# A change to a kernel

A Trainium2 kernel in raw Bass. Each change is traced through the code before it is run; then its result is given, and at the end why.

## The inputs

From the reference program:

~~~python
D_MODEL = 1024
BATCH = 1
SEQ = 1024
DEPTH = 2
CHUNK = 64
N_META = 16
S5_WIDTH = D_MODEL // 2
S5_GROUP = 16
S5_GROUPS = S5_WIDTH // S5_GROUP
S5_STATE = 64
S5_DT_MIN = 1e-3
S5_DT_MAX = 1e-1
DA_HEADS = 4
DA_HEAD_DIM = 64
DA_WIDTH = DA_HEADS * 2 * DA_HEAD_DIM
Q_BLOCK = 128
D_RNN = 1280
LRU_BLOCKS = 10
LRU_BLOCK_W = D_RNN // LRU_BLOCKS
CONV_WIDTH = 4
LRU_C = 8.0
N_GROUPS = 4
EXPERTS_PER_GROUP = 8
N_EXPERTS = N_GROUPS * EXPERTS_PER_GROUP
TOP_K_FINE = 2
D_EXPERT = 512
EXPERT_BLOCK = 128
ALPHA = (2 * DEPTH) ** 0.25
BETA = (8 * DEPTH) ** -0.25
LN_EPS = 1e-5
NEG_INF = -1e30
kernel_name = "hybrid_s5_diffattn_rglru_hmoe_block"
F32 = jnp.float32
~~~

The reference program's inputs, by name, type and shape:

~~~text
x: float32 [1, 1024, 1024]
meta: float32 [16, 1024]
l0_ln1_g: float32 [1024]
l0_ln1_b: float32 [1024]
l0_w_in: float32 [1024, 2048]
l0_s5_lambda_re: float32 [32, 64]
l0_s5_lambda_im: float32 [32, 64]
l0_s5_log_dt: float32 [32]
l0_s5_b_re: float32 [32, 64, 16]
l0_s5_b_im: float32 [32, 64, 16]
l0_s5_c_re: float32 [32, 16, 64]
l0_s5_c_im: float32 [32, 16, 64]
l0_s5_d: float32 [512]
l0_s5_w_glu: float32 [512, 512]
l0_s5_b_glu: float32 [512]
l0_da_lq1: float32 [64]
l0_da_lk1: float32 [64]
l0_da_lq2: float32 [64]
l0_da_lk2: float32 [64]
l0_da_subln_g: float32 [128]
l0_w_out: float32 [1024, 1024]
l0_ln2_g: float32 [1024]
l0_ln2_b: float32 [1024]
l0_moe_w_coarse: float32 [1024, 4]
l0_moe_b_coarse: float32 [4]
l0_moe_w_fine: float32 [4, 1024, 8]
l0_moe_b_fine: float32 [4, 8]
l0_moe_w_gate: float32 [32, 1024, 512]
l0_moe_w_up: float32 [32, 1024, 512]
l0_moe_w_down: float32 [32, 512, 1024]
l1_ln1_g: float32 [1024]
l1_ln1_b: float32 [1024]
l1_w_in: float32 [1024, 2560]
l1_conv_w: float32 [4, 1280]
l1_conv_b: float32 [1280]
l1_lru_w_a: float32 [10, 128, 128]
l1_lru_b_a: float32 [1280]
l1_lru_w_x: float32 [10, 128, 128]
l1_lru_b_x: float32 [1280]
l1_lru_lambda: float32 [1280]
l1_w_out: float32 [1280, 1024]
l1_ln2_g: float32 [1024]
l1_ln2_b: float32 [1024]
l1_moe_w_coarse: float32 [1024, 4]
l1_moe_b_coarse: float32 [4]
l1_moe_w_fine: float32 [4, 1024, 8]
l1_moe_b_fine: float32 [4, 8]
l1_moe_w_gate: float32 [32, 1024, 512]
l1_moe_w_up: float32 [32, 1024, 512]
l1_moe_w_down: float32 [32, 512, 1024]
~~~

## The kernel

This version passes the check below. Parts that the changes do not touch are left out, as marked.

~~~python
from contextlib import ExitStack
import numpy as np
import concourse.bass as bass
from concourse import mybir
P = 128
F32 = mybir.dt.float32
I32 = mybir.dt.int32
U32 = mybir.dt.uint32
ALU = mybir.AluOpType
ACT = mybir.ActivationFunctionType
AX_X = mybir.AxisListType.X
ds = bass.ds
D = 1024
KD = D // P
N_META = 16
SEQ = 1024
T = N_META + SEQ
TILES = [(0, N_META)] + [(N_META + P * i, P) for i in range(SEQ // P)]
NT = len(TILES)
# ... lines 20 to 25 left out
HEADS = 4
# ... lines 27 to 30 left out
NWIN = T // WIN
# ... lines 32 to 44 left out
        self.nc, self.at = nc, start
    def __call__(self, name, shape, dt=F32):
        self.at = (self.at + 31) // 32 * 32
# ... lines 48 to 51 left out
class Order:
    def __init__(self, eng, sem):
        self.eng, self.sem, self.base, self.k = eng, sem, 0, 0
    def __call__(self, ins, wait=True):
        self.k += 1
        ins.then_inc(self.sem, 1)
        if wait:
            self.wait()
    def wait(self):
        self.eng.wait_ge(self.sem, self.base + self.k)
    def enter(self, i, per):
        self.outer, self.per = self.base + self.k, per
        self.base, self.k = self.outer + i * per, 0
    def leave(self, count):
        assert self.k == self.per, (self.k, self.per)
        self.base, self.k = self.outer + count * self.per, 0
def bc(ap, n):
    return ap.unsqueeze(2).to_broadcast([ap.shape[0], ap.shape[1], n])
def make_constants(nc, K):
    made = K.sem("identity_made")
# ... lines 72 to 79 left out
def s5_prepare(nc, K, A):
    at = Place(nc, K.free_zt)
    small = {n: at("s5_" + n, [S5_PAIRS]) for n in (
        "lre", "lim", "dt", "lr", "xr", "ph", "n", "r", "rc", "ai", "ar", "nr", "den", "a", "b", "fr", "fi")}
    S = lambda n: small[n][:]
# ... lines 85 to 89 left out
    zeroed, loaded = K.sem("s5_zeroed"), K.sem("s5_loaded")
    dve_order, act_done = K.sem("s5p_dve_order"), K.sem("s5p_act_done")
    pe_done, ready = K.sem("s5p_pe_done"), K.sem("s5p_ready")
    asked = K.sem("s5p_asked")
    N_LOADS = 5 + 2 + 16
    with nc.psum_tensor("s5p_ps", [P, 4, 512], F32) as ps, nc.Block() as block:
# ... lines 96 to 116 left out
        def _(dve):
            do = Order(dve, dve_order)
            tt, tsc = dve.tensor_tensor, dve.tensor_scalar
            dve.wait_ge(loaded, 16 * N_LOADS)
            do(tsc(S("lr"), S("lre"), -1e-4, None, ALU.min))
            dve.wait_ge(act_done, 1)
            do(tt(S("xr"), S("lr"), S("dt"), ALU.mult), wait=False)
            do(tt(S("ph"), S("lim"), S("dt"), ALU.mult))
            do(tsc(S("n"), S("ph"), 1.0 / TWO_PI, ROUND_MAGIC, ALU.mult, ALU.add))
            do(tsc(S("n"), S("n"), -ROUND_MAGIC, None, ALU.add))
            do(dve.scalar_tensor_tensor(out=S("r"), in0=S("n"), scalar=-PI_HI, in1=S("ph"), op0=ALU.mult, op1=ALU.add))
            do(dve.scalar_tensor_tensor(out=S("r"), in0=S("n"), scalar=-PI_MID, in1=S("r"), op0=ALU.mult, op1=ALU.add))
            do(dve.scalar_tensor_tensor(out=S("r"), in0=S("n"), scalar=-PI_LO, in1=S("r"), op0=ALU.mult, op1=ALU.add))
            do(tsc(S("r"), S("r"), 3.1415925, -3.1415925, ALU.min, ALU.max))
            do(tsc(S("rc"), S("r"), -1.0, None, ALU.mult))
            do(tt(S("rc"), S("rc"), S("r"), ALU.min))
            do(tsc(S("rc"), S("rc"), TWO_PI / 4, None, ALU.add), wait=False)
# ... lines 134 to 138 left out
            do(tt(S("ar"), K.mag[:], c1, ALU.mult), wait=False)
            do(tt(S("ai"), K.mag[:], s1, ALU.mult))
            do(tsc(S("nr"), S("ar"), -1.0, None, ALU.add), wait=False)
            do(tt(S("a"), S("lr"), S("lr"), ALU.mult), wait=False)
            do(tt(S("b"), S("lim"), S("lim"), ALU.mult))
            do(tt(S("den"), S("a"), S("b"), ALU.add))
            do(dve.reciprocal(S("den"), S("den")), wait=False)
            do(tt(S("a"), S("nr"), S("lr"), ALU.mult), wait=False)
            do(tt(S("b"), S("ai"), S("lim"), ALU.mult))
            do(tt(S("fr"), S("a"), S("b"), ALU.add))
            do(tt(S("a"), S("ai"), S("lr"), ALU.mult), wait=False)
            do(tt(S("b"), S("nr"), S("lim"), ALU.mult), wait=False)
            do(tt(S("fr"), S("fr"), S("den"), ALU.mult))
            do(tt(S("fi"), S("a"), S("b"), ALU.subtract))
            do(tt(S("fi"), S("fi"), S("den"), ALU.mult))
            fr, fi = bc(S("fr"), 16), bc(S("fi"), 16)
# ... lines 155 to 159 left out
            for g in range(2):
                rows = slice(64 * g, 64 * g + 64)
# ... lines 162 to 186 left out
            for s in range(4):
                rows = slice(32 * s, 32 * s + 32)
# ... lines 189 to 193 left out
        def _(act):
            act.wait_ge(loaded, 16 * N_LOADS)
            act.activation(S("dt"), S("dt"), ACT.Exp).then_inc(act_done, 1)
            act.wait_ge(dve_order, 3)
            act.activation(K.mag[:], S("xr"), ACT.Exp).then_inc(act_done, 1)
            act.wait_ge(dve_order, 12)
            act.wait_ge(asked, 2)
            act.activation(K.cs[:, :, 1], S("rc"), ACT.Sin).then_inc(act_done, 1)
            act.activation(K.sn[:, :, 1], S("r"), ACT.Sin).then_inc(act_done, 1)
        @block.tensor
        def _(pe):
            pe.wait_ge(ready, 1)
            for c, src in enumerate((bd_re, bd_im)):
# ... lines 207 to 209 left out
            for c, src in enumerate((c_re, c_im)):
# ... lines 211 to 213 left out
def s5_and_projections(nc, K, A):
    at = Place(nc, K.free_loop)
# ... lines 216 to 226 left out
    yT, zT = K.yT, K.zT
    sem = lambda n: K.sem("s5_" + n)
    w_loaded, rows_loaded, rows_used, hT_ready = [sem(f"w_loaded{c}") for c in range(4)], sem("rows_loaded"), sem("rows_used"), sem("hT_ready")
    u_ready, u_copied, bu_ready, bu_used = sem("u_ready"), sem("u_copied"), sem("bu_ready"), sem("bu_used")
    z_ready, z_copied, g_ready, h_ready = sem("z_ready"), sem("z_copied"), sem("g_ready"), sem("h_ready")
    y_ready, y_used, dve_order, pool_order = sem("y_ready"), sem("y_used"), sem("dve_order"), sem("pool_order")
    x, meta, w = A["x"].rearrange("a b d -> (a b) d"), A["meta"], A["l0_w_in"].rearrange("(k p) c -> p k c", p=P)
    with ExitStack() as ctx:
        psum = lambda n: ctx.enter_context(nc.psum_tensor(n, [P, 512], F32))
# ... lines 236 to 240 left out
        block = ctx.enter_context(nc.Block())
        @block.sync
        def _(sp):
            sp.dma_start(rows_sb[0:N_META, :], meta).then_inc(rows_loaded, 16)
            sp.dma_start(rows_sb[N_META:WIN, :], x[0:WIN - N_META, :]).then_inc(rows_loaded, 16)
            for c in range(4):
                sp.dma_start(w_in[:, :, 512 * c:512 * c + 512], w[:, :, 512 * c:512 * c + 512]).then_inc(w_loaded[c], 16)
            with sp.Fori(1, NWIN) as i:
                sp.wait_ge(rows_used, i)
                sp.dma_start(rows_sb[0:WIN, :], x[ds(i * WIN - N_META, WIN), :]).then_inc(rows_loaded, 16)
# ... lines 251 to 295 left out
        def _(pe):
            pe_window(pe, 0, True)
            with pe.Fori(1, NWIN) as i:
# ... lines 299 to 301 left out
        def act_window(act, w):
            col = ds(w * WIN, WIN)
            act.wait_ge(rows_used, w + 1)
            for i in range(2):
                act.copy(hT[:, 4 * i:4 * i + 4, :], v4(p_z[i])).then_inc(hT_ready, 1)
            act.wait_ge(u_ready, w + 1)
            act.copy(uW[:], v4(p_u)).then_inc(u_copied, 1)
            act.copy(yT[:, :, col], v4(p_u)).then_inc(u_copied, 1)
            for q in range(4):
                act.wait_ge(z_ready, 4 * w + q + 1)
                act.copy(zT[:, 3 * q:3 * q + 3, col], p_z[q % 2][:, 0:3 * WIN].rearrange("p (j w) -> p j w", j=3)).then_inc(z_copied, 1)
        @block.scalar
        def _(act):
            with act.Fori(0, NWIN) as i:
                act_window(act, i)
        def y_add(dve, step, q, w):
            dve.wait_ge(y_ready, step + 1)
            f = (q - 2) % 4
            cols = yT[:, f, ds((w if q >= 2 else w - 1) * WIN, WIN)]
# ... lines 321 to 359 left out
        def _(dve):
            do = Order(dve, dve_order)
# ... lines 362 to 364 left out
            with dve.Fori(1, NWIN) as i:
                do.enter(i - 1, per)
                dve_window(dve, do, i, False)
                do.leave(NWIN - 1)
# ... lines 369 to 389 left out
        def _(pool):
# ... lines 391 to 393 left out
            with pool.Fori(1, NWIN) as i:
                do.enter(i - 1, per)
                pool_window(pool, do, i, False)
                do.leave(NWIN - 1)
def s5_gate(nc, K, A):
    at = Place(nc, K.free_loop)
    gT, w_glu, b_glu, gate = at("glu_g", [4, T]), at("w_glu", [4, S5W]), at("b_glu", [4]), at("glu_gate", [2, T])
    sem = lambda n: K.sem("glu_" + n)
    loaded, gelu_done, lin_ready, gate_ready, out_done = sem("loaded"), sem("gelu_done"), sem("lin_ready"), sem("gate_ready"), sem("out_done")
    yT = K.yT
    with nc.psum_tensor("p_glu", [P, 2, 3, 512], F32) as ps, nc.Block() as block:
        @block.sync
        def _(sp):
            sp.dma_start(w_glu[:], A["l0_s5_w_glu"].rearrange("(k p) c -> p k c", p=P)).then_inc(loaded, 16)
            with nc.allow_non_contiguous_dma(reason="a bias by partition"):
                sp.dma_start(b_glu[:], A["l0_s5_b_glu"].rearrange("(t p) -> p t", p=P)).then_inc(loaded, 16)
        @block.scalar
        def _(act):
            for k in range(4):
                act.activation(gT[:, k, :], yT[:, k, :], ACT.Gelu_apprx_tanh).then_inc(gelu_done, 1)
            act.wait_ge(loaded, 32)
            for f in range(4):
                act.wait_ge(lin_ready, f + 1)
                if f >= 2:
                    act.wait_ge(out_done, f - 1)
                for j, (o, n) in enumerate(CHUNKS):
                    act.activation(gate[:, f % 2, o:o + n], ps[:, f % 2, j, 0:n], ACT.Sigmoid, bias=b_glu[:, f:f + 1]).then_inc(gate_ready, 1)
        @block.tensor
        def _(pe):
            pe.wait_ge(loaded, 32)
            pe.wait_ge(gelu_done, 4)
            for f in range(4):
                if f >= 2:
                    pe.wait_ge(gate_ready, 3 * (f - 1))
                for j, (o, n) in enumerate(CHUNKS):
                    for k in range(4):
                        last = pe.matmul(ps[:, f % 2, j, 0:n], w_glu[:, k, P * f:P * f + P], gT[:, k, o:o + n], start=k == 0, stop=k == 3)
                last.then_inc(lin_ready, 1)
        @block.vector
        def _(dve):
            for f in range(4):
                dve.wait_ge(gate_ready, 3 * (f + 1))
                dve.tensor_tensor(yT[:, f, :], gT[:, f, :], gate[:, f % 2, :], ALU.mult).then_inc(out_done, 1)
            dve.wait_ge(out_done, 4)
def attention(nc, K, A):
# ... lines 439 to 455 stand in the diff
    (loaded, hide_made, lam_ready, staged, s_ready, nb_ready, exp_done, w_ready, tp_ready, tp_copied, o_ready, o_copied,
     dve_order, lexp_done, tp_clear, met) = map(sem, (
        "loaded", "hide_made", "lam_ready", "staged", "s_ready", "nb_ready", "exp_done", "w_ready", "tp_ready",
        "tp_copied", "o_ready", "o_copied", "dve_order", "lexp_done", "tp_clear", "met"))
# ... lines 460 to 469 stand in the diff
        def _(sp):
            with nc.allow_non_contiguous_dma(reason="small parameters"):
                for i, n in enumerate(("lq1", "lk1", "lq2", "lk2")):
                    sp.dma_start(lq[i][:], A["l0_da_" + n].rearrange("(a d) -> a d", a=1).to_broadcast([P, HEAD_DIM])).then_inc(loaded, 16)
                sp.dma_start(g[:], A["l0_da_subln_g"].rearrange("(p a) -> p a", a=1)).then_inc(loaded, 16)
        @block.gpsimd
        def _(pool):
            pool.memset(hide[:], 0.0).then_inc(hide_made, 1)
            pool.memset(ones[:], 1.0).then_inc(hide_made, 1)
            pool.wait_ge(hide_made, 2)
# ... lines 480 to 491 stand in the diff
                    pe.sem_inc(met, 1)
# ... lines 493 to 514 stand in the diff
                    k0, kk = TILES[kt]
                    last = pe.transpose(tp[0:kk, kt % 4, 0:m], w[0:m, k0:k0 + kk], K.ident[0:m, 0:m])
                last.then_inc(tp_ready, 1)
            pe.wait_ge(tp_copied, 1 + hd * TPH + tp_at(qi) + GRP[qi])
            pe.wait_ge(o_copied, 1 + hd * NT + qi)
            if qi == 0:
                pe.sem_inc(met, 1)
            for kt in range(qi + 1):
                kk = TILES[kt][1]
                last = pe.matmul(po[0:m, 0:P], wT[0:kk, kt, 0:m], v_rows[0:kk, kt, :], start=kt == 0, stop=kt == qi)
            last.then_inc(o_ready, 1)
        @block.tensor
# ... lines 527 to 559 stand in the diff
        def _(act):
            act.sem_inc(tp_copied, 1)
# ... lines 562 to 591 stand in the diff
            dve.wait_ge(tp_ready, 1 + hd * TPH + tp_at(qi))
            dve.scalar_tensor_tensor(out=w[0:m, 0:n], in0=prob[0][0:m, 0:n], scalar=r[0:m, 0:1], in1=prob[1][0:m, 0:n],
                                     op0=ALU.mult, op1=ALU.add).then_inc(w_ready, 1)
        def out_copy(dve, hd, qi):
            m = TILES[qi][1]
            dve.wait_ge(o_ready, hd * NT + qi + 1)
            dve.tensor_copy(o_sb[0:m, qi, ds(hd * P, P)], po[0:m, 0:P]).then_inc(o_copied, 1)
        @block.vector
        def _(dve):
# ... lines 601 to 607 stand in the diff
            dve.wait_ge(lam_ready, 1)
            dve.tensor_tensor_reduce(prod[:], lq[2][:], lq[3][:], 1.0, 0.0, ALU.mult, ALU.add, ldot[:, 1:2]).then_inc(lam_ready, 1)
# ... lines 610 to 629 stand in the diff
        order2 = sem("dve_order2")
        @block.vector
# ... lines 632 to 639 stand in the diff
            ov = o_sb[:].rearrange("p i (h e) -> p (i h) e", h=HEADS)
            for i in range(NT):
                v = ov[:, HEADS * i:HEADS * i + HEADS, :]
                dve.tensor_tensor(v, v, bc(rs[:, HEADS * i:HEADS * i + HEADS], P), ALU.mult).then_inc(on_ready, 1)
            dve.wait_ge(on_ready, NT)
        @block.scalar
        def _(act):
            act.wait_ge(ms_ready, 1)
            act.activation(rs[:], ss[:], ACT.Sqrt).then_inc(sd_ready, 1)
            act.wait_ge(order2, 1)
            for i in range(NT):
                q0, m = TILES[i]
                act.wait_ge(oT_ready, i + 1)
                act.mul(K.daT[:, :, q0:q0 + m], ps[:, i % 2, :, 0:m], g[:, 0:1]).then_inc(oT_copied, 1)
        @block.tensor
        def _(pe):
            for i in range(NT):
                q0, m = TILES[i]
                pe.wait_ge(on_ready, i + 1)
                if i >= 2:
                    pe.wait_ge(oT_copied, i - 1)
                for h in range(HEADS):
                    last = pe.transpose(ps[:, i % 2, h, 0:m], o_sb[0:m, i, P * h:P * h + P], K.ident[0:m, 0:m])
                last.then_inc(oT_ready, 1)
def load_rows(eng, buf, source, i, sem):
    m = TILES[i][1]
    eng.dma_start(buf[0:m, :], source(i)).then_inc(sem, 16)
class Norm:
    def __init__(self, nc, K, name, at):
        self.K, self.nc = K, nc
        self.st, self.mv, self.ve, self.sd, self.rs = (at(f"{name}_{n}", [w]) for n, w in (
            ("stats", 12), ("mean_var", 2), ("var_eps", 1), ("dev", 1), ("rec_dev", 1)))
        self.gain, self.bias = at(name + "_gain", [D]), at(name + "_bias", [D])
        self.var_ready, self.dev_ready, self.xn_ready, self.gained, self.h_ready, self.params = (
            K.sem(f"{name}_{n}") for n in ("var_ready", "dev_ready", "xn_ready", "gained", "h_ready", "params"))
    def load(self, sp, gain, bias):
        for t, src in ((self.gain, gain), (self.bias, bias)):
# ... lines 677 to 692 left out
    def pool(self, pool, i):
# ... lines 694 to 700 left out
        pool.tensor_tensor(z, z, self.bias[0:m, :], ALU.add).then_inc(self.h_ready, 1)
def project_and_norm(nc, K, A, layer, slices, w_out, w_name, at, residual):
    L = f"l{layer}"
# ... lines 704 to 707 left out
    sem = lambda n: K.sem(f"{L}_out_{n}")
    w_loaded, r_loaded, res_loaded = sem("w_loaded"), sem("r_loaded"), [sem("res_loaded0"), sem("res_loaded1")]
    o_ready, z_done, order, turned, hT_ready, lg_ready, lg_done, stored = map(sem, (
        "o_ready", "z_done", "order", "turned", "hT_ready", "lg_ready", "lg_done", "stored"))
    with ExitStack() as ctx:
        po = [[ctx.enter_context(nc.psum_tensor(f"{L}_po{b}{h}", [P, 512], F32)) for h in range(2)] for b in range(2)]
        pt = [ctx.enter_context(nc.psum_tensor(f"{L}_pt{h}", [P, 4, P], F32)) for h in range(2)]
        pl = ctx.enter_context(nc.psum_tensor(f"{L}_pl", [P, 36], F32))
        block = ctx.enter_context(nc.Block())
# ... lines 717 to 739 left out
        def _(pe):
            pe.wait_ge(w_loaded, 32)
            for i in range(NT + 1):
                if i < NT:
# ... lines 744 to 746 left out
                    for h in range(2):
                        for k, y in enumerate(slices):
                            last = pe.matmul(po[i % 2][h][0:m, :], y[:, t0:t0 + m], w_out[:, k, 512 * h:512 * h + 512], start=k == 0, stop=k == ns - 1)
                        last.then_inc(o_ready, 1)
# ... lines 751 to 765 left out
        def _(act):
            for i in range(NT + 1):
                if i < NT:
                    norm.act(act, i)
                if i >= 1:
                    m = TILES[i - 1][1]
                    act.wait_ge(turned, i)
                    for h in range(2):
                        act.copy(hT[:, 4 * h:4 * h + 4, 0:m], pt[h][:, :, 0:m]).then_inc(hT_ready, 1)
        @block.vector
        def _(dve):
            do = Order(dve, order)
            do(dve.memset(K.logits[:, 0, :], 0.0))
            for i in range(NT + 1):
                if i < NT:
                    m = TILES[i][1]
                    dve.wait_ge(res_loaded[i % 2], 16 * (i // 2 + 1))
                    for h in range(2):
                        c = slice(512 * h, 512 * h + 512)
                        dve.wait_ge(o_ready, 2 * i + h + 1)
# ... lines 786 to 800 left out
NBLK = NE + (2 * T) // P
NOVER = NBLK - NE
MAX_OVER = T // P
NO_ROW = 1.0e6
def route(nc, K, layer):
    L = f"l{layer}"
    at = Place(nc, K.base)
    n = lambda name, shape, dt=F32: at(f"{L}_rt_{name}", shape, dt)
    iota, rev, thr, tok = n("iota", [P]), n("rev", [8]), n("thr", [MAX_OVER]), n("tok", [NT])
    tri, ones, valid = n("tri", [P]), n("ones", [P]), n("valid", [NT])
# ... lines 811 to 822 left out
    Pm, B, R = [n(f"Pm{i}", [P]) for i in range(2)], [n(f"B{i}", [NBLK]) for i in range(2)], [n(f"R{i}", [3, NBLK]) for i in range(2)]
    rowf, isz = n("rowf", [NBLK]), n("isz", [NBLK])
    ind, ind2, ov = n("ind", [NOVER, NE]), n("ind2", [NOVER, NE]), n("ov", [2, NOVER])
    sem = lambda x: K.sem(f"{L}_rt_{x}")
    made, order, exp_in, exp_done, m_ready, cum_ready, oh_ready, tab_used, tab_ready = map(sem, (
        "made", "order", "exp_in", "exp_done", "m_ready", "cum_ready", "oh_ready", "tab_used", "tab_ready"))
    lg = K.logits
    with nc.psum_tensor(L + "_p_cum", [P, 2, 512], F32) as pc, nc.psum_tensor(L + "_p_tab", [P, 3, NBLK], F32) as ptab, nc.Block() as block:
        @block.gpsimd
        def _(pool):
            kw = dict(allow_small_or_imprecise_dtypes=True)
            pool.iota(iota[:], pattern=[[1, P]], base=0, channel_multiplier=0, **kw).then_inc(made, 1)
            pool.iota(rev[:], pattern=[[-1, 8]], base=8, channel_multiplier=0, **kw).then_inc(made, 1)
            pool.iota(thr[:], pattern=[[P, MAX_OVER]], base=P, channel_multiplier=0, **kw).then_inc(made, 1)
            pool.iota(tok[:, 0:1], pattern=[[1, 1]], base=0, channel_multiplier=1, **kw).then_inc(made, 1)
            pool.iota(tok[:, 1:NT], pattern=[[P, NT - 1]], base=N_META, channel_multiplier=1, **kw).then_inc(made, 1)
            pool.memset(ones[:], 1.0).then_inc(made, 1)
# ... lines 840 to 843 left out
            pool.affine_select(out=valid[:, 0:1], in_=valid[:, 0:1], compare_op=ALU.is_gt, fill=0.0, base=N_META, pattern=[[0, 1]], channel_multiplier=-1).then_inc(made, 1)
        @block.scalar
        def _(act):
            act.wait_ge(exp_in, 1)
            act.activation(dif[:], dif[:], ACT.Exp).then_inc(exp_done, 1)
            act.wait_ge(exp_in, 2)
            act.activation(e2[:], e2[:], ACT.Exp).then_inc(exp_done, 1)
        @block.tensor
        def _(pe):
# ... lines 853 to 855 left out
            pe.matmul(pc[:, 1, 0:NT * NE], ones[:], Ms[:].rearrange("p i e -> p (i e)"), start=True, stop=True).then_inc(cum_ready, 1)
# ... lines 857 to 861 left out
        def _(dve):
# ... lines 863 to 866 left out
            def first_of_max(values, maxi, v, hot, width):
                do(red(maxi[:], values, AX_X, ALU.max))
                do(tt(v[:], values, bc(maxi[:], width), ALU.is_equal))
                do(tt(v[:], v[:], rev[:, 0:width].unsqueeze(1).to_broadcast([P, NT, width]), ALU.mult))
                do(red(vm[:], v[:], AX_X, ALU.max))
# ... lines 872 to 875 left out
            do(red(sel[:], f48[:].rearrange("p i g e -> p i e g"), AX_X, ALU.add))
# ... lines 877 to 886 left out
            dve.wait_ge(exp_done, 2)
            do(red(pg[:], dif[:], AX_X, ALU.add), wait=False)
# ... lines 889 to 893 left out
            for k in range(2):
                do(dve.tensor_copy(vals[:, :, k, 0], tok[:]), wait=False)
                do(ts(vals[:, :, k, 1], tok[:], float(1 + k * T), None, ALU.add), wait=False)
# ... lines 897 to 903 left out
            do(red(nover[:], gt[:], AX_X, ALU.add), wait=False)
# ... lines 905 to 911 left out
            do(red(ov[:, 1, :], ind[:], AX_X, ALU.add), wait=False)
            do(tt(ind2[:], ind[:], iota[:, 0:NE].unsqueeze(1).to_broadcast([P, NOVER, NE]), ALU.mult))
            do(red(ov[:, 0, :], ind2[:], AX_X, ALU.add))
            do(dve.tensor_copy(K.over[:], ov[:]), wait=False)
            for k in range(2):
                for out, per_expert in ((pk, pos[:]), (ek, iota[:, 0:NE].unsqueeze(1).to_broadcast([P, NT, NE])),
                                        (ok, ob[:].unsqueeze(1).to_broadcast([P, NT, NE]))):
                    do(tt(tmp[:], M[k][:], per_expert, ALU.mult))
                    do(red(out[:], tmp[:], AX_X, ALU.add))
                do(tt(q8[:], bc(pk[:], MAX_OVER), thr[:].unsqueeze(1).to_broadcast([P, NT, MAX_OVER]), ALU.is_ge))
                do(red(qk[:], q8[:], AX_X, ALU.add))
# ... lines 923 to 944 left out
def experts(nc, K, A, layer):
    L = f"l{layer}"
    at = Place(nc, K.base)
# ... lines 948 to 959 left out
    for phase in ("main", "over"):
        main = phase == "main"
        sem = lambda x: K.sem(f"{L}_{phase}_{x}")
        pair = lambda x: [sem(x + "0"), sem(x + "1")]
        g_loaded, u_loaded, d_loaded, gathered, scattered = map(pair, ("g_loaded", "u_loaded", "d_loaded", "gathered", "scattered"))
        x_turned, xT_a, xT_v, g_ready, u_ready, silu_done, hid_done, h_turned, hT_ready, y_ready, y_a, y_v, idx_done, row_done, paced = map(sem, (
            "x_turned", "xT_a", "xT_v", "g_ready", "u_ready", "silu_done", "hid_done", "h_turned", "hT_ready", "y_ready",
            "y_a", "y_v", "idx_done", "row_done", "paced"))
        with ExitStack() as ctx:
            psum = lambda x, s: ctx.enter_context(nc.psum_tensor(f"{L}_{phase}_{x}", s, F32))
            pg, pu, ph = psum("pg", [P, 512]), psum("pu", [P, 512]), psum("ph", [P, 4, P])
            px, py = [psum(f"px{i}", [P, 4, P]) for i in range(2)], [psum(f"py{i}", [P, 512]) for i in range(2)]
            block = ctx.enter_context(nc.Block())
            def load(sp, e, i, b, par):
                if not is_at(b, 0):
                    sp.wait_ge(u_ready, b - 1)
                sp.dma_start(wg[par][:], w_src["gate"][ds(e, 1)].rearrange("a p x -> (a p) x")).then_inc(g_loaded[par], 16)
                sp.dma_start(wu[par][:], w_src["up"][ds(e, 1)].rearrange("a p x -> (a p) x")).then_inc(u_loaded[par], 16)
                if not is_at(b, 0):
                    sp.wait_ge(y_ready, 2 * (b - 1))
                sp.dma_start(wd[par][:], w_src["down"][ds(e, 1)].rearrange("a p x -> (a p) x")).then_inc(d_loaded[par], 16)
            def gather(pool, col, i, b, par):
# ... lines 982 to 984 left out
                pool.tensor_copy(gi[par][:], K.tok_idx[:, ds(col, 1)]).then_inc(idx_done, 1)
# ... lines 986 to 988 left out
            def gate_column(pool, col, b, par):
# ... lines 990 to 992 left out
                pool.tensor_copy(gc[par][:], K.gates[:, ds(col, 1)]).then_inc(row_done, 1)
            def scatter(pool, col, i, b, par):
                if not is_at(b, 0):
                    pool.wait_ge(scattered[par], 16 * i)
                pool.tensor_copy(ri[par][:], K.row_idx[:, ds(col, 1)]).then_inc(row_done, 1)
# ... lines 998 to 1001 left out
                pool.indirect_dma_start(K.y_dram, bass.IndirectOffsetOnAxis(ap=ri[par][:], axis=0), yb[par][:], None,
                                        bounds_check=2 * T - 1, oob_is_err=False).then_inc(scattered[par], 16)
# ... lines 1004 to 1026 left out
            def down(pe, i, b, par):
                pe.wait_ge(hT_ready, b + 1)
                pe.wait_ge(d_loaded[par], 16 * (i + 1))
                for h, used in enumerate((y_a, y_v)):
# ... lines 1031 to 1062 left out
            if main:
                def walk(eng, step):
                    for b in range(4):
                        step(b // 2, b, b % 2)
                    with eng.Fori(2, NE // 2 - 2) as i:
# ... lines 1068 to 1073 left out
                def _(sp):
                    for par in range(2):
                        load(sp, par, 0, par, par)
                    with sp.Fori(1, NE // 2) as i:
# ... lines 1078 to 1107 left out
                def _(act):
                    def step(i, b, par):
                        if is_at(b, 0):
                            copy_x(act, act.copy, 0, 0, 0, xT_a)
                        if not is_at(b, NE):
                            silu(act, b)
                        if not (is_at(b, NE - 1) or is_at(b, NE)):
                            copy_x(act, act.copy, 0, b + 1, 1 - par, xT_a)
# ... lines 1116 to 1131 left out
            else:
                def each(eng, step):
                    def one(i, par):
                        j = 2 * i + par
                        used = eng.value_load(K.over[0:1, 1, ds(j, 1)], min_val=0, max_val=1)
# ... lines 1137 to 1142 left out
                    with eng.Fori(1, NOVER // 2) as i:
# ... lines 1144 to 1146 left out
                def _(sp):
                    def step(i, j, par):
                        e = sp.value_load(K.over[0:1, 0, ds(j, 1)], min_val=0, max_val=NE - 1)
# ... lines 1150 to 1152 left out
                def _(pool):
# ... lines 1154 to 1159 left out
                    over_done = sem("over_done")
# ... lines 1161 to 1184 left out
def combine_and_norm(nc, K, A, layer):
    L, lastl = f"l{layer}", layer == DEPTH - 1
    at = Place(nc, K.base)
# ... lines 1188 to 1190 left out
    sem = lambda n: K.sem(f"{L}_cb_{n}")
    y_loaded, z_done, order, turned, hT_ready, stored = [sem("y_loaded0"), sem("y_loaded1")], sem("z_done"), sem("order"), sem("turned"), sem("hT_ready"), sem("stored")
    with ExitStack() as ctx:
# ... lines 1194 to 1196 left out
        def _(sp):
            norm.load(sp, A[L + "_ln2_g"], A[L + "_ln2_b"])
            for i in range(NT + 2):
                if i < NT:
# ... lines 1201 to 1203 left out
                    for k, y in enumerate((y0, y1)):
                        sp.dma_start(y[i % 2][0:m, :], K.y_dram[k * T + t0:k * T + t0 + m, :]).then_inc(y_loaded[i % 2], 16)
# ... lines 1206 to 1239 left out
        def _(act):
            for i in range(NT + 1):
                if i < NT:
                    norm.act(act, i)
                if i >= 1 and not lastl:
                    t0, m = TILES[i - 1]
                    act.wait_ge(turned, i)
                    for h in range(2):
                        act.copy(K.hT[:, 4 * h:4 * h + 4, t0:t0 + m], pt[(i - 1) % 2][h][:, :, 0:m]).then_inc(hT_ready, 1)
def rglru(nc, K, A):
    at = Place(nc, K.free_hT)
# ... lines 1251 to 1260 left out
    sem = lambda n: K.sem("lru_" + n)
    loaded, w_loaded = sem("loaded"), [sem("w_loaded0"), sem("w_loaded1")]
    (order, z_exp, z_in, sp_done, prm_ready, rec_ready, rec_copied, gate_ready, gelu_done, xc_ready, ga_ready, sig_done,
     at_done, v_ready, s_done, y_done) = map(sem, (
# ... lines 1265 to 1268 left out
    with ExitStack() as ctx:
# ... lines 1270 to 1273 left out
        def weights(sp, n, par):
            sp.dma_start(wz[par][:, :, 0, :], w[:, :, ds(n * P + D_RNN, P)]).then_inc(w_loaded[par], 16)
            sp.dma_start(wz[par][:, :, 1, :], w[:, :, ds(n * P, P)]).then_inc(w_loaded[par], 16)
            sp.dma_start(wax[par][:, 0, :], A["l1_lru_w_a"][ds(n, 1)].rearrange("a d e -> (a d) e")).then_inc(w_loaded[par], 16)
            sp.dma_start(wax[par][:, 1, :], A["l1_lru_w_x"][ds(n, 1)].rearrange("a d e -> (a d) e")).then_inc(w_loaded[par], 16)
# ... lines 1279 to 1317 left out
        def acts(act, n, par):
            for j, (o, c) in enumerate(CHUNKS):
                act.wait_ge(rec_ready, NC * n + j + 1)
                act.copy(rec[par][:, 3 + o:3 + o + c], pr[:, j, 0:c]).then_inc(rec_copied, 1)
# ... lines 1322 to 1325 left out
            for s in range(2 * NC):
# ... lines 1327 to 1329 left out
                act.activation((ra, ii)[g][:, o:o + c], pa[s % 2][:, 0:c], ACT.Sigmoid, bias=pc[:, 5 + g:6 + g]).then_inc(sig_done, 1)
            act.wait_ge(sig_done, 1 + 2 * NC * (n + 1))
            act.activation(t[:], ra[:], ACT.Tanh, scale=pc[:, 8:9]).then_inc(at_done, 1)
            act.activation(a[:], ra[:], ACT.Exp, scale=pc[:, 7:8]).then_inc(at_done, 1)
# ... lines 1334 to 1336 left out
        def _(act):
# ... lines 1338 to 1340 left out
            act.activation(m1[:], m1[:], ACT.Exp, scale=-1.0).then_inc(z_exp, 1)
# ... lines 1342 to 1344 left out
        def block_dve(dve, do, n, par):
# ... lines 1346 to 1366 left out
            dve.tensor_tensor(K.y1T[:, ds(n, 1), :].rearrange("p a t -> p (a t)"), t[:], gg[:], ALU.mult).then_inc(y_done, 1)
# ... lines 1368 to 1406 left out
class Kept:
    def __init__(self, nc):
        self.nc, self.sems = nc, []
    def sem(self, name):
# ... lines 1411 to 1421 left out
    at = Place(nc, nc.sbuf_base)
# ... lines 1423 to 1428 left out
    at = Place(nc, K.base)
# ... lines 1430 to 1434 left out
    K.zT = at("zT", [12, T])
# ... lines 1436 to 1446 left out
    at = Place(nc, K.free_zt)
# ... lines 1448 to 1462 left out
    at = Place(nc, K.free_y1T)
# ... lines 1464 to 1485 left out
~~~

## The check

Each version is built for the chip and then run in the instruction-level simulator with its race detector on. The run must end, and the outputs must be finite and agree with the reference within bounds. A version can fail by a data race, a semaphore race, a deadlock, NaN or inf, wrong values, a read of memory that it has not written, or a refusal by the build. The simulator fills memory that was never written with NaN and refuses most reads of bytes that still belong to an earlier tile. The race detector takes semaphore waits and drains, with what follows from them, as order. Queue order serves between TensorE's matmuls and transposes, except in the row-tile case below; on another engine it does not order a compute instruction's write after an earlier compute instruction's read, whatever the distance. It also counts as data races, when nothing orders them, two engines on one PSUM bank and 32-partition quadrant, reads included; two matmuls from different row tiles of one tiling mode into one bank and quadrant; and two Pool instructions in which different Q7 cores both read or both write the same 16 partitions, the cores being counted from each operand's start partition. A wait on an engine's compute instruction covers its earlier compute instructions. Most reads of SBUF or PSUM bytes last written under another tensor's name are refused, padding included.

## Change 1, to the kernel above

~~~diff
--- before.py
+++ after.py
@@ -439,17 +439,19 @@
     at = Place(nc, K.free_loop)
     K.daT = at("daT", [HEADS, T])
     K.free_da = at.at
-    qs, ks, vs = at("q_head", [T]), at("k_head", [T]), at("v_head", [T])
+    qh, kh, vh = ([at(f"{x}_head{i}", [T]) for i in range(2)] for x in "qkv")
     v_rows = at("v_rows", [NT, P])
-    prob = [at(f"prob{c}", [T]) for c in range(2)]
+    probs = [[at(f"prob{b}{c}", [T]) for c in range(2)] for b in range(2)]
     w = at("w_rows", [T])
+    mx2, l2 = at("row_max2", [2]), at("row_sum2", [2, 2])
     wT = at("w_cols", [NT, P])
     hide, ones = at("hide", [P]), at("ones64", [64])
     lq = [at(f"lq{i}", [HEAD_DIM]) for i in range(4)]
     ldot, lexp, nlam = at("ldot", [2]), at("lexp", [2]), at("nlam", [1])
     prod = at("lprod", [HEAD_DIM])
-    mx, nb, l, r, nl = at("row_max", [2]), at("row_bias", [2]), at("row_sum", [2]), at("row_rec", [2]), at("row_nl", [1])
-    o_sb, sq = at("o_rows", [NT, 512]), at("o_sq", [NT, 512])
+    mx, nb, r, nl = at("row_max", [2]), at("row_bias", [2]), at("row_rec", [2]), at("row_nl", [1])
+    sums = [at(f"row_sum{b}", [2]) for b in range(2)]
+    o_sb, sq = at("o_rows", [NT, 512]), at("o_sq", [2 * P])
     ss, rs, g = at("o_ss", [NT * HEADS]), at("o_rs", [NT * HEADS]), at("subln", [1])
     zT, scale = K.zT, HEAD_DIM ** -0.5
     sem = lambda n: K.sem("da_" + n)
@@ -460,10 +462,12 @@
     GRP = [i // 4 + 1 for i in range(NT)]
     TP0 = 3
     TPH = TP0 + sum(GRP)
+    WIDE = 1024
     tp_at = lambda qi: TP0 + sum(GRP[:qi])
     with ExitStack() as ctx:
-        S = [ctx.enter_context(nc.psum_tensor(f"scores{c}", [P, 1536], F32)) for c in range(2)]
-        tp = ctx.enter_context(nc.psum_tensor("tp", [P, 4, P], F32))
+        S = [ctx.enter_context(nc.psum_tensor(f"scores{c}", [P, WIDE], F32)) for c in range(2)]
+        tail = ctx.enter_context(nc.psum_tensor("scores_tail", [P, 2, N_META], F32))
+        tps = [ctx.enter_context(nc.psum_tensor(f"tp{i}", [P, 4, P], F32)) for i in range(2)]
         po = ctx.enter_context(nc.psum_tensor("po", [P, 512], F32))
         block = ctx.enter_context(nc.Block())
         @block.sync
@@ -480,12 +484,15 @@
             for c in range(2):
                 pool.memset(hide[64 * c:64 * c + 1, 0:64], NEG).then_inc(hide_made, 1)
             pool.wait_ge(hide_made, 4)
-            with pool.Fori(0, HEADS) as hd:
-                pool.wait_ge(tp_ready, 1 + hd * TPH)
-                pool.tensor_copy(vs[:], zT[:, ds(hd + 2 * HEADS, 1), :].rearrange("p a t -> p (a t)")).then_inc(staged, 1)
-        def scores(pe, hd, qi):
+            for hd in range(HEADS):
+                if hd >= 2:
+                    pool.wait_ge(o_ready, (hd - 1) * NT)
+                for kind, t in enumerate((qh, kh, vh)):
+                    pool.tensor_copy(t[hd % 2][:], zT[:, HEADS * kind + hd, :]).then_inc(staged, 1)
+        def scores(pe, hd, par, qi):
             q0, m = TILES[qi]
             n = q0 + m
+            qs, ks = qh[par], kh[par]
             for c in range(2):
                 if qi == 0:
                     pe.wait_ge(exp_done, 1 + hd * NT * 2)
@@ -493,22 +500,26 @@
                 else:
                     pe.wait_ge(exp_done, 1 + (hd * NT + qi) * 2 + c - 1)
                 r = slice(64 * c, 64 * c + 64)
+                place = lambda a, b: S[c][0:m, a:b] if a < WIDE else tail[0:m, c, a - WIDE:b - WIDE]
                 cuts = list(range(0, n, 512)) + [n]
                 for a, b in zip(cuts, cuts[1:]):
                     lo = max(a, n - 64)
                     masked = qi > 0 and lo < b
+                    if c == 1 and a >= WIDE:
+                        pe.wait_ge(s_ready, (hd * NT + qi) * 2 + 1)
                     if not masked or lo > a:
                         end = lo if masked else b
-                        last = pe.matmul(S[c][0:m, a:end], qs[r, q0:q0 + m], ks[r, a:end], start=True, stop=True)
+                        last = pe.matmul(place(a, end), qs[r, q0:q0 + m], ks[r, a:end], start=True, stop=True)
                     if masked:
-                        pe.matmul(S[c][0:m, lo:b], qs[r, q0:q0 + m], ks[r, lo:b], start=True, stop=False)
-                        last = pe.matmul(S[c][0:m, lo:b], hide[r, 0:m], ones[r, 0:b - lo], start=False, stop=True)
+                        pe.matmul(place(lo, b), qs[r, q0:q0 + m], ks[r, lo:b], start=True, stop=False)
+                        last = pe.matmul(place(lo, b), hide[r, 0:m], ones[r, 0:b - lo], start=False, stop=True)
                 last.then_inc(s_ready, 1)
-        def weigh(pe, hd, qi):
+        def weigh(pe, hd, par, qi):
             q0, m = TILES[qi]
             pe.wait_ge(w_ready, 1 + hd * NT + qi + 1)
             for gq in range(GRP[qi]):
-                pe.wait_ge(tp_copied, 1 + hd * TPH + tp_at(qi) + gq)
+                pe.wait_ge(tp_copied, 1 + hd * TPH + tp_at(qi) + gq - 1)
+                tp = tps[(par * TPH + tp_at(qi) + gq) % 2]
                 if qi == 0:
                     pe.sem_inc(met, 1)
                 for kt in range(4 * gq, min(4 * gq + 4, qi + 1)):
@@ -527,33 +538,43 @@
         def _(pe):
             pe.sem_inc(tp_ready, 1)
             pe.wait_ge(hide_made, 4)
-            pe.wait_ge(tp_clear, 1)
-            with pe.Fori(0, HEADS) as hd:
+            pe.wait_ge(tp_clear, 2)
+            def head(hd, par):
                 pe.wait_ge(staged, 3 * hd + 3)
+                vs = vh[par]
                 for gv in range(TP0):
                     pe.wait_ge(tp_copied, 1 + hd * TPH + gv)
+                    tp = tps[(par * TPH + gv) % 2]
                     for kt in range(4 * gv, min(4 * gv + 4, NT)):
                         k0, kk = TILES[kt]
                         last = pe.transpose(tp[0:kk, kt % 4, :], vs[:, k0:k0 + kk], K.ident[:])
                     last.then_inc(tp_ready, 1)
                 for qi in range(NT):
                     if qi == 0:
-                        scores(pe, hd, 0)
+                        scores(pe, hd, par, 0)
                     if qi + 1 < NT:
-                        scores(pe, hd, qi + 1)
-                    weigh(pe, hd, qi)
+                        scores(pe, hd, par, qi + 1)
+                    weigh(pe, hd, par, qi)
+            with pe.Fori(0, HEADS // 2) as i:
+                for par in range(2):
+                    head(2 * i + par, par)
         def exps(act, hd, qi):
             q0, m = TILES[qi]
             n = q0 + m
-            act.wait_ge(w_ready, 1 + hd * NT + qi)
+            act.wait_ge(w_ready, 1 + hd * NT + qi - 1)
             for c in range(2):
                 act.wait_ge(nb_ready, (hd * NT + qi) * 2 + c + 1)
-                act.activation(prob[c][0:m, 0:n], S[c][0:m, 0:n], ACT.Exp, bias=nb[0:m, c:c + 1], scale=scale,
-                               accum_out=l[0:m, c:c + 1]).then_inc(exp_done, 1)
-        def copies(act, hd, qi):
+                prob, kw = probs[qi % 2][c], dict(bias=nb[0:m, c:c + 1], scale=scale)
+                if n <= WIDE:
+                    act.activation(prob[0:m, 0:n], S[c][0:m, 0:n], ACT.Exp, accum_out=sums[qi % 2][0:m, c:c + 1], **kw).then_inc(exp_done, 1)
+                else:
+                    act.activation(prob[0:m, 0:WIDE], S[c][0:m, :], ACT.Exp, accum_out=l2[0:m, c, 0:1], **kw)
+                    act.activation(prob[0:m, WIDE:n], tail[0:m, c, :], ACT.Exp, accum_out=l2[0:m, c, 1:2], **kw).then_inc(exp_done, 1)
+        def copies(act, hd, par, qi):
             m = TILES[qi][1]
             for gq in range(GRP[qi]):
                 act.wait_ge(tp_ready, 1 + hd * TPH + tp_at(qi) + gq + 1)
+                tp = tps[(par * TPH + tp_at(qi) + gq) % 2]
                 n = min(4, qi + 1 - 4 * gq)
                 act.copy(wT[:, 4 * gq:4 * gq + n, 0:m], tp[:, 0:n, 0:m]).then_inc(tp_copied, 1)
         @block.scalar
@@ -562,30 +583,39 @@
             act.sem_inc(exp_done, 1)
             act.wait_ge(lam_ready, 2)
             act.activation(lexp[:], ldot[:], ACT.Exp).then_inc(lexp_done, 1)
-            with act.Fori(0, HEADS) as hd:
-                act.wait_ge(tp_ready, 1 + hd * TPH)
-                act.copy(qs[:], zT[:, ds(hd, 1), :].rearrange("p a t -> p (a t)")).then_inc(staged, 1)
+            def head(hd, par):
                 for gv in range(TP0):
                     act.wait_ge(tp_ready, 1 + hd * TPH + gv + 1)
                     n = min(4, NT - 4 * gv)
-                    act.copy(v_rows[:, 4 * gv:4 * gv + n, :], tp[:, 0:n, :]).then_inc(tp_copied, 1)
+                    act.copy(v_rows[:, 4 * gv:4 * gv + n, :], tps[(par * TPH + gv) % 2][:, 0:n, :]).then_inc(tp_copied, 1)
                 for qi in range(NT):
                     if qi == 0:
                         exps(act, hd, 0)
                     if qi + 1 < NT:
                         exps(act, hd, qi + 1)
-                    copies(act, hd, qi)
+                    copies(act, hd, par, qi)
+            with act.Fori(0, HEADS // 2) as i:
+                for par in range(2):
+                    head(2 * i + par, par)
         def maxima(dve, do, hd, qi):
             q0, m = TILES[qi]
             n = q0 + m
             for c in range(2):
                 dve.wait_ge(s_ready, (hd * NT + qi) * 2 + c + 1)
-                do(dve.tensor_reduce(mx[0:m, c:c + 1], S[c][0:m, 0:n], AX_X, ALU.max))
+                if n <= WIDE:
+                    do(dve.tensor_reduce(mx[0:m, c:c + 1], S[c][0:m, 0:n], AX_X, ALU.max))
+                else:
+                    do(dve.tensor_reduce(mx2[0:m, 0:1], S[c][0:m, :], AX_X, ALU.max), wait=False)
+                    do(dve.tensor_reduce(mx2[0:m, 1:2], tail[0:m, c, :], AX_X, ALU.max))
+                    do(dve.tensor_reduce(mx[0:m, c:c + 1], mx2[0:m, :], AX_X, ALU.max))
                 dve.tensor_scalar(nb[0:m, c:c + 1], mx[0:m, c:c + 1], -scale, None, ALU.mult).then_inc(nb_ready, 1)
         def combine(dve, do, hd, qi):
             q0, m = TILES[qi]
             n = q0 + m
             dve.wait_ge(exp_done, 1 + (hd * NT + qi) * 2 + 2)
+            prob, l = probs[qi % 2], sums[qi % 2]
+            if n > WIDE:
+                do(dve.tensor_reduce(l[0:m, :], l2[0:m, :, :], AX_X, ALU.add))
             do(dve.reciprocal(r[0:m, :], l[0:m, :]))
             do(dve.tensor_tensor(nl[0:m, :], r[0:m, 1:2], nlam[0:m, :], ALU.mult))
             do(dve.tensor_scalar(prob[1][0:m, 0:n], prob[1][0:m, 0:n], nl[0:m, 0:1], None, ALU.mult))
@@ -601,7 +631,8 @@
             do = Order(dve, dve_order)
             dve.sem_inc(w_ready, 1)
             dve.sem_inc(o_copied, 1)
-            dve.memset(tp[:], 0.0).then_inc(tp_clear, 1)
+            for tp in tps:
+                dve.memset(tp[:], 0.0).then_inc(tp_clear, 1)
             do(dve.memset(o_sb[:, 0, :], 0.0))
             dve.wait_ge(loaded, 80)
             dve.tensor_tensor_reduce(prod[:], lq[0][:], lq[1][:], 1.0, 0.0, ALU.mult, ALU.add, ldot[:, 0:1]).then_inc(lam_ready, 1)
@@ -610,20 +641,21 @@
             dve.wait_ge(lexp_done, 1)
             do(dve.tensor_tensor(nlam[:], lexp[:, 1:2], lexp[:, 0:1], ALU.subtract))
             do(dve.tensor_scalar(nlam[:], nlam[:], -LAM_INIT, None, ALU.add))
-            with dve.Fori(0, HEADS) as hd:
-                do.enter(hd, 5 * NT)
-                dve.wait_ge(tp_ready, 1 + hd * TPH)
-                dve.tensor_copy(ks[:], zT[:, ds(hd + HEADS, 1), :].rearrange("p a t -> p (a t)")).then_inc(staged, 1)
+            def head(hd):
                 for qi in range(NT):
                     if qi == 0:
                         maxima(dve, do, hd, 0)
-                    if qi + 1 < NT:
-                        maxima(dve, do, hd, qi + 1)
                     combine(dve, do, hd, qi)
                     if qi:
                         out_copy(dve, hd, qi - 1)
+                    if qi + 1 < NT:
+                        maxima(dve, do, hd, qi + 1)
                 out_copy(dve, hd, NT - 1)
-                do.leave(HEADS)
+            with dve.Fori(0, HEADS // 2) as i:
+                do.enter(i, 2 * (5 * NT + 5))
+                for par in range(2):
+                    head(2 * i + par)
+                do.leave(HEADS // 2)
             dve.wait_ge(o_copied, 1 + HEADS * NT)
     with nc.psum_tensor("p_oT", [P, 2, 4, P], F32) as ps, nc.Block() as block:
         ms_ready, sd_ready, on_ready, oT_ready, oT_copied, g_ready = map(sem, ("ms_ready", "sd_ready", "on_ready", "oT_ready", "oT_copied", "g_ready"))
@@ -632,8 +664,10 @@
         def _(dve):
             do = Order(dve, order2)
             do(dve.tensor_scalar(g[:], g[:], 1.0 - LAM_INIT, None, ALU.mult), wait=False)
-            do(dve.tensor_tensor(sq[:], o_sb[:], o_sb[:], ALU.mult))
-            do(dve.tensor_reduce(ss[:], sq[:].rearrange("p i (h e) -> p (i h) e", h=HEADS), AX_X, ALU.add))
+            for i in range(NT):
+                for h in range(HEADS):
+                    o = o_sb[:, i, P * h:P * h + P]
+                    do(dve.tensor_tensor_reduce(sq[:, P * ((HEADS * i + h) % 2):P * ((HEADS * i + h) % 2) + P], o, o, 1.0, 0.0, ALU.mult, ALU.add, ss[:, HEADS * i + h:HEADS * i + h + 1]), wait=h == HEADS - 1 or h == 1)
             dve.tensor_scalar(ss[:], ss[:], 1.0 / P, LN_EPS, ALU.mult, ALU.add).then_inc(ms_ready, 1)
             dve.wait_ge(sd_ready, 1)
             do(dve.reciprocal(rs[:], rs[:]))
~~~

### Trace

1. Inventory, in diff order.
- Allocations: `qs/ks/vs` become `qh/kh/vh` pairs and `prob` becomes `probs[2][2]`. `mx2`, `l2` and the `sums` pair are new, and `sq` shrinks to 256 floats.
- PSUM: `S[c]` goes from 1536 to 1024 columns. `tail` `[P, 2, 16]` is new, and `tp` becomes `tps[0..1]`.
- Pool: all three copies per head, unrolled, `staged`, new wait on `o_ready`.
- `scores`: `place`, columns from 1024 in `tail`, and one wait on `s_ready`.
- `weigh`: the `tp_copied` wait is one lower, with `tps` by parity. `head(hd, par)` runs under a Fori of two trips, with `tp_clear` 2.
- ACT: `w_ready` wait one lower, two activations for the wide tile, no staging copy.
- DVE: wide branches, `maxima(qi+1)` moved behind `combine(qi)` and `out_copy(qi-1)`, order count 2*(5*NT+5), no staging copy.
- Norm block: 36 `tensor_tensor_reduce` instead of two large operations.

2. Sizes. NT = 9, and tile 8 has q0 = 912, m = 128, n = 1040. Tile 7 has n = 912, so only tile 8 is wide. GRP is 1,1,1,1,2,2,2,2,3, sum 15, and TPH = 18. PSUM is 2+2 banks for `S`, 2 for `tps`, 1 for `po` and 1 for `tail` if each tensor gets its own bank, eight in all. Whether `psum_tensor` pads the 128-byte `tail` is not in the printed lines. SBUF grows by five T rows (20,800 B) and loses about 17,400 B in `sq`. `K.free_loop` is left out, so no total can be formed.

3. Staging. For hd = 2 the Pool waits `o_ready` >= 9, which is the last po matmul of head 0. TensorE completes matmuls in order, so every read of `qh[0]`, `kh[0]` and `vh[0]` is over. For hd = 3 the value is 18. `pe.wait_ge(staged, 3 * hd + 3)` then covers all three copies. The removed `tp_ready` waits guarded the single buffers, which no longer exist.

4. Does the transpose parity agree? Group g = hd*18 + offset. Since 18 is even, `(par * TPH + ...) % 2` equals g % 2 on both engines. `weigh` waits for 1 + g - 1, so copies 0..g-2 are done, and g-2 is the earlier user of that buffer. For head 0, qi = 0, g = 3: value 3, copies 0 and 1 done, buffer 1 free. Before the po matmuls the full `GRP[qi]` wait remains. Rows that a 16-row transpose leaves alone were cleared by the memset loop, and `tp_clear` 2 covers both buffers.

5. Is there a cycle after the DVE reorder? DVE runs max0, comb0, max1, comb1, out0, max2. PE runs scores0, scores1, weigh0, scores2, weigh1. ACT runs exps0, exps1, copies0, exps2. comb0 needs exps0. exps1 needs max1, which needs scores1, which needs exps0. out0 needs weigh0, which needs comb0 and copies0, the latter behind exps1. max2 needs scores2, behind weigh0. Tile 8 has the same chain: out_copy(6) needs weigh(6), issued before scores(8). At the head boundary `out_copy(8)` needs weigh(8), whose inputs come from comb8 and copies8. No cycle appears.

6. Reuse of `probs`, `r` and `nb`. exps(2) waits `w_ready` >= 2, so comb0 is done. exps of tile 0 in head 1 waits only for 9, which leaves tile 8 of head 0 open in `probs[0]`. That is closed by `nb_ready`: `maxima(hd+1, 0)` follows the combine, and its `do(...)` wait covers the earlier DVE read. The same wait separates the read of `r` in the `w` operation from the next `reciprocal`. `nb` is rewritten after `combine` waited for `exp_done`. `mx2` is rewritten for c = 1 only after the waited reduce that read it.

7. Order count. A plain tile issues 2 + 3 = 5. Tile 8 issues 6 + 4 = 10. A head gives 8*5 + 10 = 50 = 5*NT + 5, doubled 100, so `leave` is satisfied.

8. Wide tile on TensorE. Cuts are 0, 512, 1024, 1040. For a = 512, lo = 976; for a = 1024, lo = 1024, so both masked matmuls write `tail[0:128, c, 0:16]`. The shapes fit `ones[r, 0:16]`. For either c the output lies in the one bank that holds `tail`: 64 bytes for c = 0, and the next 64 for c = 1.

9. What keeps PE's write of `tail[:, 1, :]` from DVE's read of `tail[:, 0, :]`? PE's guard is `pe.wait_ge(s_ready, (hd * NT + qi) * 2 + 1)`, at head 0 a value of 17. That increment comes from PE's own `last.then_inc(s_ready, 1)` for c = 0, so it says only that PE's c = 0 matmuls finished. PE's other wait for c = 1 is `exp_done` >= 1 + 16 + 0 = 17, which stands for tile 7. DVE in `maxima(0, 8)` waits for the same `s_ready` 17, then reads `S[0]` and `tail[0:m, 0, :]`. Both sides are released by one value, and nothing flows from DVE's read back to PE. DVE's earlier waits, `exp_done` of tile 7 and `o_ready` of tile 6, place nothing of scores(8) c = 1 before the read.

10. Disjoint columns do not help. The Trainium skill's PSUM page states that two engines on one bank and 32-partition quadrant collide even at different addresses, reads included. All four quadrants are used, since m = 128.

11. A second pair: after `nb_ready` for c = 0 (value 17), ACT reads `tail[0:m, 0, :]` in its second activation. DVE goes on to c = 1, whose `s_ready` 18 may already be met, and reads `tail[0:m, 1, :]`. No DVE wait names `exp_done` of tile 8 before that read. ACT against DVE on one bank is likewise unordered. Formerly each `S[c]` had its own three banks, so neither pair met.

12. Sums and norm. ACT's first wide activation has no increment, but `exp_done` on the second covers it. Reducing `l2[0:m, :, :]` over its last axis gives `[m, 2]`, the shape of `l`. In the norm block slots alternate 0,1,0,1 with waits after h = 1 and h = 3, so each slot's earlier write is complete before reuse. Each sum has its own column in `ss`.

13. Weighing. Values, counts and progress trace clean. The `tail` bank carries at least two cross-engine pairs with no order, met at head 0, tile 8, on every schedule as far as ordering goes. The remaining alternative is a build refusal if a 128-byte `tail` shifts `tps` across a bank edge, which the printed lines do not settle. The forecast is a data race on the PSUM bank of `tail`, first PE's c = 1 write against DVE's c = 0 read.

Verdict before the run: it fails with a data race (chance of passing: 5 in 100).

### Result

The version failed with a data race.

~~~text
PsumBankConflict: PSUM bank conflict (core 0): PE WRITE(scores_tail) and the earlier DVE READ(scores_tail) both use PSUM bank 4, partitions 0-31, and nothing orders them: the earlier instruction is DVE instruction #1042 and engine PE is only synchronized with DVE instructions through #1035.
Prior Instruction I-3121 : DVE TensorReduce out=[dt.float32@row_max2_1576_set+1:[[2, 128], [1, 1]]] in=[dt.float32@scores_tail_set:[[32, 128], [1, 16]]] op=AluOpType.max axis=AxisListType.X  update:S[da_dve_order]++1
Current Instruction I-1915 :  PE Matmult wait:S[da_s_ready]>=R[PE_tmp_1907] out=[dt.float32@scores_tail_set+16:[[32, 128], [1, 16]]] in=[dt.float32@k_head0_1566_set+67584:[[1040, 64], [1, 16]], dt.float32@q_head0_1564_set+67472:[[1040, 64], [1, 128]]] start_tensor_calc=True stop_tensor_calc=False tile_size=(64, 128) tile_position=(64, 0) 
~~~

## Trying a fix

Steps 9 to 11 found this: PE's `tail` write for c = 1 (I-1915) meets DVE's c = 0 reduce (I-3121, #1042) in bank 4, with PE synchronized only through #1035. Waiting for tile 8's first `exp_done` orders both readers before PE, and thereby DVE's c = 1 read.

~~~diff
--- before.py
+++ after.py
@@ -507,5 +507,5 @@
                     masked = qi > 0 and lo < b
                     if c == 1 and a >= WIDE:
-                        pe.wait_ge(s_ready, (hd * NT + qi) * 2 + 1)
+                        pe.wait_ge(exp_done, (hd * NT + qi) * 2 + 2)
                     if not masked or lo > a:
                         end = lo if masked else b
~~~

At head 0 the value is 18, raised by ACT's c = 0 `tail` read, which follows DVE's reduces through `nb_ready`. PE's c = 1 write then follows both reads, and `s_ready` carries that order to DVE. ACT needs only c = 0 scores and weigh(6), both issued earlier, so no cycle appears. No count or allocation changes. The remaining risk is a hidden fault at the head boundary or in the norm block; the traced waits there hold. Chance of passing: 87 in 100.

The patched version passed the check.

The run confirms the cause and cures it for the simulator's check; the patched version was not run on a chip. Given up: on tile 8, PE's last c = 1 columns and DVE's c = 1 reduces wait behind ACT's c = 0 exponentials. "ACT needs only c = 0 scores and weigh(6)" is too narrow: it also needs `nb_ready` from DVE, which comes after combine(7) and out_copy(6). Those rest on PE work issued before the new wait, so the conclusion that no cycle appears stands.

## Why change 1 failed

The deciding rule is in the check's text and in the Trainium skill's PSUM page: two engines that use one bank and 32-partition quadrant with nothing ordering them conflict even at different columns, reads included. Before the change each `S[c]` had its own banks, and `exp_done` of the previous tile for the same c covered every earlier reader there.

A chip is exposed too: that page reports an error status and wrong reads for a TensorE write beside a VectorE read. Whether the two overlap in time here was not run.

The trace in hindsight. The forecast was right, by the right cause; step 9 decided it, and steps 10 and 11 hold as well. The counts of steps 2, 7 and 9 stand when recounted.

The second pair in step 11, ACT reading `tail` for c = 0 beside DVE for c = 1, is not in the message; the code supports it, and no run showed it alone. The patched version orders it as well: PE's c = 1 `s_ready` now comes after ACT's c = 0 read, and DVE waits for that `s_ready`. The replaced `s_ready` wait also kept the two row tiles apart in the `tail` bank; the new wait still does, since ACT's c = 0 exponentials come after PE's c = 0 matmuls.

Doubts settled: the build accepted the layout, with `scores_tail` in bank 4, and neither the PSUM nor the SBUF space refused it. Steps 2 and 13 had left that to unprinted lines.

To carry over. When PSUM results share a bank, check every two accesses by different engines to the same 32-partition quadrant of it, reads included and even where the columns are disjoint. Waits, directly or through a third engine, must put one of the two after the other; a wait that shows only the waiting engine's own progress does not.
